# A change to a kernel

A Trainium2 kernel in raw Bass. Each change is traced through the code before it is run; then its result is given, and at the end why.

## The inputs

From the reference program:

~~~python
D_MODEL = 1024
BATCH = 1
SEQ = 256
DEPTH = 2
N_MIXERS = 2
HEAD_DIM = 64
MEM_LEN = 256
MEM_HEADS = 4
MEM_WIDTH = MEM_HEADS * HEAD_DIM
MIX_WIDTH = D_MODEL - MEM_WIDTH
CONV_WIDTH = 31
MOBA_HEADS = MIX_WIDTH // HEAD_DIM
MOBA_BLOCK = 256
MOBA_TOPK = 3
Q_CHUNK = 64
N_GROUPS = 4
EXPERTS_PER_GROUP = 8
EXPERT_TOPK = 2
D_EXPERT = 512
LN_EPS = 1e-5
DEEPNORM_ALPHA = (2 * DEPTH) ** 0.25
DEEPNORM_BETA = (8 * DEPTH) ** -0.25
N_CONV_LAYERS = (DEPTH + 1) // 2
N_MOBA_LAYERS = DEPTH // 2
ROPE_THETA = 10000.0
NORM_EPS = 1e-6
Q_BLOCK = 128
BIG = 1e9
NSA_HEADS = 8
NSA_KV_GROUPS = 2
NSA_HEADS_PER_GROUP = NSA_HEADS // NSA_KV_GROUPS
CMP_BLOCK = 32
CMP_STRIDE = 16
CMP_HIDDEN = 256
SLC_BLOCK = 64
SLC_TOPK = 16
WINDOW = 512
NSA_WIDTH = NSA_HEADS * HEAD_DIM
NSA_KV_WIDTH = NSA_KV_GROUPS * HEAD_DIM
DIFF_HEADS = 4
DIFF_QK_WIDTH = DIFF_HEADS * 2 * HEAD_DIM
DIFF_V_DIM = 2 * HEAD_DIM
DIFF_WIDTH = DIFF_HEADS * DIFF_V_DIM
SGU_CHUNK = 128
SGU_GROUPS = 4
SGU_WIDTH = 512
def setup_inputs(seed=0):
    out = dict(first_inputs(seed))
    for name, value in second_inputs(seed + 1).items():
        if name != "x":
            out[name + "_2"] = value
    return out
def setup_inputs(seed=0):
    import zlib
    import numpy as np
    out = dict(_drawn_inputs(seed))
    spreads = {}
    factors = {'conv_ln_g': 5.135,
     'conv_ln_b': 3.993,
     'b_rg': 7.473,
     'b_re': 5.455,
     'cmp_pos_k_2': 34.195,
     'cmp_pos_v_2': 3.013,
     'diff_lk1_2': 5.392,
     'diff_lk2_2': 22.432,
     'sgu_norm_2': 7.36,
     'b_merge_2': 8.0,
     'diff_subln_2': 2.715}
    for name, (base, spread) in spreads.items():
        noise = np.random.default_rng([zlib.crc32(name.encode()), seed]).standard_normal(out[name].shape)
        drawn = base * np.exp(spread * noise) if base else spread * noise
        out[name] = __import__('jax').numpy.asarray(drawn.astype(out[name].dtype))
    for name, factor in factors.items():
        out[name] = (out[name] * factor).astype(out[name].dtype)
    return out
~~~

## The kernel

This version passes the check below. Parts that the changes do not touch are left out, as marked.

~~~python
import math
import numpy as np
import concourse.bass as bass
from concourse import mybir
from collections import namedtuple
from contextlib import ExitStack
F = mybir.dt.float32
FR = mybir.dt.float32r
I32 = mybir.dt.int32
ACT = mybir.ActivationFunctionType
ALU = mybir.AluOpType
AX = mybir.AxisListType
# ... lines 13 to 15 left out
UNIT = 4096
# ... lines 17 to 46 left out
    at, cols = {}, []
    k = 0
    for name, a in c.items():
        at[name] = (k, a.shape[1])
# ... lines 51 to 53 left out
class Paper:
    def then_inc(self, sem, by=1):
        return self
# ... lines 57 to 61 left out
class Seq:
# ... lines 63 to 71 left out
    def at(self, *key):
        return 0 if self.known is None else self.known[key]
    def has(self, *key):
        return self.known is not None and key in self.known
    def wait_ge(self, sem, value):
        if value > self.seen.get(id(sem), 0):
            self.e.wait_ge(sem, value)
            self.seen[id(sem)] = value
    def own(self, but=0):
        self.wait_ge(self.done, self.n - but)
class Unit:
    def __init__(self, src, a, n, slot, halves=1):
        self.src, self.halves, self.slot = src, halves, slot
        self.before, slot.unit, self.freed, self.after = slot.unit, self, None, None
# ... lines 86 to 88 left out
        for h in range(halves):
            slot.loads[h] += 1
            self.nth.append(slot.loads[h])
class Slot:
    def __init__(self, ap, *landed):
        self.ap, self.landed, self.loads, self.unit = ap, landed, [0, 0], None
class Piece:
    def __init__(self, k, unit, ap, hi, lo, before):
        self.k, self.unit, self.ap, self.before = k, unit, ap, before
        a, n = ap.shape[1], ap.shape[2]
        self.a = a
        self.hi, self.lo = (t[:, 0:a * n].rearrange("p (a n) -> p a n", a=a) for t in (hi, lo))
class Job:
    def __init__(self, tag, q, k, causal, buf, gate=None, lam=None, heads=2):
        self.tag, self.q, self.k, self.causal, self.heads = tag, q, k, causal, heads
        self.gate, self.lam = gate, lam
        self.before, self.value, self.need, self.need_a, self.banks, self.turns = None, None, None, None, None, None
        self.P, self.PT, self.sm, self.nm, self.r4 = buf
    def keys(self, t):
        return 128 * (t + 1) if self.causal else 256
def bc_mid(a, k):
    return a.unsqueeze(1).broadcast_to([a.shape[0], k, a.shape[1]])
def bc_end(a, k):
    return a.unsqueeze(len(a.shape)).broadcast_to([*a.shape, k])
def major(w, n0, n1):
    return w.rearrange("(p c) n -> p c n", p=128)[:, :, n0:n1]
def rows(w, n0, n1):
    return w.rearrange("(c p) n -> p c n", p=128)[:, :, n0:n1]
def two(a):
    return a.rearrange("p (t d) -> p t d", t=2)
def eights(a):
    return a[:, 0:2048].rearrange("p (c t) -> p c t", c=8)
def program(nc, I, out):
    const_at, const_np = constants()
    with ExitStack() as ctx:
        def sem(name):
            return ctx.enter_context(nc.semaphore(name))
        def sb(name, n, dt=F, of=ctx):
            return of.enter_context(nc.sbuf_tensor(name, [128, n], dt))
        def scope(*spec):
# ... lines 129 to 135 stand in the diff
        OVER = ("hot", "hotw", "rows", "rowsin", "g0in", "g0", "g1in", "g1", "u0in", "u0", "u1in", "u1", "silu", "gated",
                "turn", "turned", "d0in", "d0", "d1in", "d1", "y", "back", "added", "rolled", "next")
# ... lines 138 to 147 stand in the diff
        RB = sb("RB", 144)[:, :].rearrange("p (l k n) -> p l k n", l=2, k=2)
        GF = sb("GF", 32)[:, :].rearrange("p (l k c) -> p l k c", l=2, k=2)
        GN = sb("GN", 32)[:, :].rearrange("p (l k c) -> p l k c", l=2, k=2)
        W2 = sb("W2", 512)
        CS = sb("CS", 512)
        FLAG = sb("FLAG", 2, I32)
        NLAM = sb("NLAM", 2)[:, :]
        COS, SIN = CS[:, 0:256], CS[:, 256:512]
        ps = ctx.enter_context(nc.psum_tensor("ps", [128, 8, 512], F))
        banks = [ps[:, i, :] for i in range(8)]
        def C(name):
            k, n = const_at[name]
            return CST[:, k:k + n]
        places = {}
# ... lines 162 to 168 stand in the diff
            return SM[:, k:k + n]
        loads, pieces, feeds = [], [], {}
        turn = [0]
        into = dict(ring=ring)
        def begin(name, pool):
            feeds[name] = [len(pieces), 0]
            into.update(name=name, pool=pool)
        def unit(src, a, n, halves=1):
            u = Unit(src, a, n, into["ring"][turn[0] % len(into["ring"])], halves)
            turn[0] += 1
            loads.extend((u, h) for h in range(u.halves))
            return u
        def cut(u, ap):
            pool = into["pool"]
            hi, lo, before = pool.pop(0)
            pieces.append(Piece(len(pieces), u, ap, hi, lo, before))
            pool.append((hi, lo, pieces[-1]))
            feeds[into["name"]][1] += 1
            u.freed = [(1, ("lo", pieces[-1].k))]
        def dense(src, a, n, by="n"):
            u = unit(src, a, n)
            if a * n <= 2048:
                parts = [u.ap]
            elif by == "a":
                k = (a + 1) // 2
                parts = [u.ap[:, 0:k], u.ap[:, k:a]]
            else:
                parts = [u.ap[:, :, 0:256], u.ap[:, :, 256:n]]
            for ap in parts:
                cut(u, ap)
        def wide(w, lo, hi, by="n"):
            for n in range(lo, hi, 512):
                dense(major(w, n, min(n + 512, hi)), 8, min(512, hi - n), by)
        with ExitStack() as b1:
            GB, MK, MV = (sb(x, n, F, b1) for x, n in (("GB", 2048), ("MK", 1024), ("MV", 512)))
# ... lines 204 to 206 left out
            MIX, MOE = [], []
            for l in range(2):
                AR, XH, XL, YH, YL, *W = scope((f"ARm{l}", 11144, F), *[(f"{x}m{l}", 2048, FR) for x in ("XH", "XL", "YH", "YL")],
                                               *[(f"W{x}m{l}{i}", 2048, FR) for x in "HL" for i in range(2)])
                MIX.append((W, (eights(XH), eights(XL)), (YH, YL), AR))
                begin(f"mix{l}", [(W[i], W[2 + i], None) for i in range(2)])
                if l == 0:
                    kv = unit(major(I["w_mem_kv"], 0, 512), 8, 512, 2)
                    for n in (0, 256):
                        cut(kv, kv.ap[:, :, n:n + 256])
                    w = I["conv_w_in"][0]
                    wide(w, 1536, 1792)
                    both = [unit(major(w, n, n + 512), 8, 512) for n in (0, 768)]
                    for n in (0, 256):
                        for u in both:
                            cut(u, u.ap[:, :, n:n + 256])
                    wide(w, 512, 768)
                    wide(w, 1280, 1536)
                else:
                    w = I["moba_w_in"][0]
                    for n in (2304, 512, 1280, 2048):
                        wide(w, n, n + 256)
                    qkv = [unit(major(w, n, n + 512), 8, 512) for n in (0, 768, 1536)]
                    for n in (0, 256):
                        for u in qkv:
                            cut(u, u.ap[:, :, n:n + 256])
                if l == 0:
                    for n in range(0, 1024, 512):
                        dense(rows(I["w_o"][l], n, n + 512), 8, 512)
                else:
                    both = [unit(rows(I["w_o"][l], n, n + 512), 8, 512) for n in (0, 512)]
# ... lines 238 to 250 stand in the diff
                for n, (pair, q) in enumerate(order):
                    us = []
                    for x in range(2):
                        e = (l, (2 * pair + x) // 8, (2 * pair + x) % 8)
                        if q < 2:
                            src = major(I[("w_gate", "w_up")[q]][e], 0, 512), 8, 512
                        else:
                            src = I["w_down"][e].rearrange("(p c) n -> p c n", p=128), 4, 1024
                        u = Unit(*src, slots[0], 2 if n == 4 or n > 45 else 1)
                        if slots[0] in extra:
                            u.after = (l, extra.index(slots[0]))
                        slots.append(slots.pop(0))
                        u.freed = [(0, ("moe", l, pair, q, h)) for h in range(2)]
                        us.append(u)
                    loads.extend((u, h) for h in range(us[0].halves) for u in us)
                    MU[pair][q] = us
                _, XP = scope((f"over{l}", 5632, F), (f"XP{l}", 2048, F))
                MOE.append((t, MU, two(XP[:, :])))
        CV = [sb(f"C{x}{i}", 2048, FR) for x in "HL" for i in range(2)]
        CV = [(CV[i], CV[2 + i], None) for i in range(2)]
        XTHL = sb("XTHL", 4096, FR)[:, :].rearrange("p (c t) -> p c t", c=8)
        XT = XTHL[:, :, 0:256], XTHL[:, :, 256:512]
        NG1 = sb("NG1", 1024)[:, :]
        DR = sb("DR", 256)[:, :].rearrange("p (t m) -> p t m", t=2)
        B2, RAWS = [], []
        k = turn[0] % 4
        into["ring"], WORK = (ring[k:] + ring[:k])[0:3], (ring[k:] + ring[:k])[3].ap
        turn[0] = 0
        for l in range(2):
            with ExitStack() as m:
                O2 = [sb(f"{x}{l}", 3072, FR, m) for x in ("OH", "OL")]
# ... lines 282 to 286 left out
            w = I["w_in_2"][l]
# ... lines 288 to 290 left out
            for k, n in enumerate(("cmp_k_w1_2", "cmp_v_w1_2")):
                u = unit(I[n][l].rearrange("(j p) n -> p j n", p=128), 16, 256)
# ... lines 293 to 300 left out
            for br in range(3):
                for h in range(2):
                    k = 1024 * br + 512 * h
                    wide(I["w_merge_2"][l], k, k + 512)
                    dense(rows(I["w_branch_%s_2" % "abc"[br]][l], 512 * h, 512 * h + 512), 4, 512)
            for n in range(0, 1024, 512):
                dense(rows(I["w_out_2"][l], n, n + 512), 8, 512, "a")
            begin(f"ffn{l}", CV)
            for n in range(0, D_FF, 512):
                for w in ("w_ffn1_2", "w_ffn3_2"):
                    wide(I[w][l], n, min(n + 512, D_FF))
            w2 = rows(I["w_ffn2_2"][l], 0, 1024)
# ... lines 313 to 319 left out
        def take(key, i=None):
            if i is None:
# ... lines 322 to 324 left out
            if last is not None:
                assert a.known is None or a.has(*last) or v.has(*last), last
# ... lines 327 to 514 left out
        def v_normed(j):
# ... lines 516 to 519 left out
            if j.gate is not None:
                v.own()
                v.e.tensor_tensor(rt, rt, j.gate, ALU.mult).then_inc(dve_done, v.put())
            if j.lam is not None:
                v.own()
                v.e.tensor_scalar(rt[:, :, 1], rt[:, :, 1], j.lam, None, ALU.mult).then_inc(dve_done, v.put())
            v.own()
            for t in range(2):
                ks = j.keys(t)
                if j.lam is not None:
# ... lines 530 to 538 left out
            if j.lam is not None:
# ... lines 540 to 610 left out
                if i:
                    fill(i)
                if i + 2 < n:
                    v_max(jobs[i + 2], range(k - 2, 2))
                if i:
                    out(jobs[i - 1])
        def a_attend(jobs, out=nothing, fill=nothing, begun=False):
            n = len(jobs)
            if not begun:
                a_exp(jobs[0])
            fill(0)
            for i in range(n + 1):
                if i:
                    a_turned(jobs[i - 1])
                if i + 1 < n:
                    a_exp(jobs[i + 1])
                if i:
                    fill(i)
                    out(jobs[i - 1])
        def chain(jobs, value, n=3):
            for i, j in enumerate(jobs):
                j.before, j.value = jobs[i - 2] if i > 1 else None, value[i]
                j.banks, j.turns = (2 * i % n, (2 * i + 1) % n), n
            return jobs
        def buffers(P, PT):
            return [(P[i], PT[i], small(f"sum{i}", 4), small(f"max{i}", 4), small(f"inv{i}", 4)) for i in range(2)]
        def mix_area(l, k, n):
            return MIX[l][3][:, k:k + n]
        MEM = two(mix_area(0, 0, 2048))
        DW = mix_area(0, 9396, 186)
        VR, PR, DWR = mix_area(0, 2048, 128), mix_area(0, 2176, 128), mix_area(0, 2304, 768)
# ... lines 642 to 683 stand in the diff
            def mem_ready(t):
                p.wait_ge(cst_in, 16)
                p.wait_ge(mem_in[t], 16)
            def x_ready(t):
                p.wait_ge(x_in, 16)
            p_transposed("mem", MEM, mem_ready)
            pc = p_piece("mix0", 0)
            p.wait_ge(dve_done, v.at("mem", 1, 4))
            for j in range(2):
                p_feat(("mk", j), pc, j * 128, ms)
            p_transposed("x0", X, x_ready)
            pc = p_piece("mix0", 1)
            for t in range(2):
                p_toks(("mv", t), pc, t, ms)
            b = take(("vec", 0))
            p.wait_ge(vec_in, VEC_IN)
            p.e.transpose(b[:, 0:68], VR[0:68, :], C("ident")[0:68, 0:68])
            p.e.transpose(b[:, 68:132], PR[0:64, :], C("ident")[0:64, 0:64]).then_inc(pe_done, p.put("vec", 0))
            b = take(("vec", 1))
            for j in range(6):
                m = p.e.transpose(b[:, j * 31:j * 31 + 31], DWR[0:31, j * 128:j * 128 + 128], C("ident")[0:31, 0:31])
            m.then_inc(pe_done, p.put("vec", 1))
        def act_memory():
            a.wait_ge(cst_in, 16)
            a.e.activation(EYE, C("ident"), ACT.Copy).then_inc(act_done, a.put())
            a.e.activation(UNSEEN, C("madd"), ACT.Copy).then_inc(act_done, a.put())
# ... lines 710 to 715 stand in the diff
                a.wait_ge(pe_done, p.at("mv", t))
                a.e.activation(MV[:, t, :], tile("mv", t)[:, 0:256], ACT.Copy).then_inc(act_done, a.put("mv", t))
        def dve_memory():
            v_transposed("mem", ms)
            v_next("mix0", 0)
            for j in range(2):
                b = tile("mk", j)
                v.wait_ge(pe_done, p.at("mk", j))
                v.wait_ge(pool_done, g.at("zero mk"))
                v.e.tensor_copy(MK[0:64, j, 0, :], b[0:64, 0:256])
                v.e.tensor_copy(MK[64:128, j, 1, :], b[64:128, 0:256]).then_inc(dve_done, v.put("mk", j))
            v_transposed("x0", MIX[0][1])
            v_next("mix0", 1)
            v.wait_ge(pe_done, p.at("vec", 0))
            v.e.tensor_copy(VT[:, 0:132], tile("vec", 0)[:, 0:132]).then_inc(dve_done, v.put("vec", 0))
            v.wait_ge(pe_done, p.at("vec", 1))
            v.e.tensor_copy(DW, tile("vec", 1)[:, 0:186]).then_inc(dve_done, v.put("vec", 1))
        def dve_router():
            b = mix_area(0, 6836, 288).rearrange("p (c n) -> p c n", c=8)
            v.wait_ge(route_in, ROUTE_IN)
            for l in range(2):
                w = WR[:, 288 * l:288 * l + 288].rearrange("p (c n) -> p c n", c=8)
                v.own()
                v.e.tensor_tensor(b, w, bc_end(GF[:, l, 1, :], 36), ALU.mult).then_inc(dve_done, v.put())
                v.own()
                v.e.tensor_tensor(w, w, bc_end(GF[:, l, 0, :], 36), ALU.mult).then_inc(dve_done, v.put("router", l))
                v.e.reduce_sum(RB[:, l, 1, :], b.rearrange("p c n -> p n c"), AX.X).then_inc(dve_done, v.put())
                v.own()
                v.e.reduce_sum(RB[:, l, 0, :], w.rearrange("p c n -> p n c"),
                               AX.X).then_inc(dve_done, v.put("router parts"))
        def dve_router_sums():
# ... lines 747 to 749 left out
            v.e.tensor_tensor(RB[:, :, 1, :], rb[:, :, 1, :], BR[:, :].rearrange("p (l n) -> p l n", l=2),
# ... lines 751 to 807 left out
        def pe_conv():
            p.wait_ge(dve_done, v.at("x0", 1, 4))
            for s, n in enumerate(U_ORDER):
# ... lines 811 to 815 left out
            for n, (k, j) in enumerate(pe_taps):
# ... lines 817 to 837 left out
            for n, j in enumerate(SUMS):
# ... lines 839 to 844 left out
        def act_conv():
            def diag(n):
# ... lines 847 to 849 left out
                a.wait_ge(dve_done, v.at("vec", 1))
                a.e.activation(DG[:, n % 8, :], C("ident"), ACT.Identity,
                               scale=DWJ[:, j, k:k + 1]).then_inc(act_done, a.put("tap", n))
            for s, n in enumerate(U_ORDER):
# ... lines 854 to 873 left out
            load_gb(I["ln1_g"][0], I["ln1_b"][0])
# ... lines 875 to 880 left out
            for n, j in enumerate(SUMS):
# ... lines 882 to 898 left out
        def dve_conv():
# ... lines 900 to 921 left out
            for s, n in enumerate(U_ORDER):
# ... lines 923 to 944 left out
            for n, (k, j) in enumerate(taps_c):
# ... lines 946 to 1000 left out
        for i, part in enumerate((6, 7, 4, 5, 0, 1, 2, 3)):
            moba_jobs[i].part = part
            moba_jobs[i].need, moba_jobs[i].need_a = (("k", i - 2), ("q", i - 2)) if i > 1 else (None, ("qm", i))
        def pe_moba():
# ... lines 1005 to 1020 left out
            for i in range(8):
                if i < 6:
                    for n, q in enumerate("qk"):
# ... lines 1024 to 1042 left out
        def act_moba():
# ... lines 1044 to 1049 left out
            load_gb(I["ln1_g"][1], I["ln1_b"][1])
# ... lines 1051 to 1126 left out
        def pe_conv_out():
            ys = tuple(eights(t) for t in MIX[0][2])
            for i, (n, t) in enumerate(WO_BEGUN):
# ... lines 1130 to 1149 left out
        def pe_logits(l, t):
            m = moes[l]
            b = take(("logits", l, t))
            for c in range(8):
                if c % 4 == 0:
                    p.wait_ge(act_done, a.at(f"xt{l}", t, c))
                i = p.e.matmul(b[0:36, 0:128], m.wr[:, c, :], m.XT[:, c, t * 128:t * 128 + 128], start=c == 0, stop=c == 7)
# ... lines 1157 to 1236 left out
        for l in range(2):
            m = Moe()
            t, m.units, XP = MOE[l]
# ... lines 1240 to 1255 left out
            m.wr = WR[:, 288 * l:288 * l + 288].rearrange("p (c n) -> p c n", c=8)
# ... lines 1257 to 1272 left out
            assert k + 256 <= 3072
# ... lines 1274 to 1422 left out
        def dve_gather(l, q):
            m = moes[l]
            for c in (0, 4):
                b = tile("xg", l, q, c).rearrange("p (k s) -> p k s", k=2)
                v.wait_ge(pe_done, p.at("xg", l, q, c))
                for k in range(2):
                    v.e.tensor_scalar(m.XG[:, c + k, :], b[:, k, :], GF[:, l, 0, c + k:c + k + 1],
                                      GF[:, l, 1, c + k:c + k + 1], ALU.mult, ALU.add).then_inc(dve_done, v.put("xg", l, q, c))
# ... lines 1431 to 1438 left out
        def act_gather(l, q):
            m = moes[l]
            for c in (2, 6):
                b = tile("xg", l, q, c).rearrange("p (k s) -> p k s", k=2)
                a.wait_ge(pe_done, p.at("xg", l, q, c))
                for k in range(2):
                    a.e.activation(m.XG[:, c + k, :], b[:, k, :], ACT.Identity, bias=GF[:, l, 1, c + k:c + k + 1],
                                   scale=GF[:, l, 0, c + k:c + k + 1]).then_inc(act_done, a.put("xg", l, q, c))
# ... lines 1447 to 1469 left out
            a.e.activation(m.H, tile("up", l, pair, 0), ACT.Silu).then_inc(act_done, a.put("up", l, pair, 0))
# ... lines 1471 to 1474 left out
            v.e.tensor_tensor(m.H, m.H, tile("up", l, pair, 1), ALU.mult).then_inc(dve_done, v.put("up", l, pair, 1))
# ... lines 1476 to 1500 left out
        def pe_last_down(l):
            m = moes[l]
            bs = [[take(("down", l, pair, n), i) for n, i in enumerate(ii)] for pair, ii in ((14, (B_Y0, B_Y1)), (15, (B_G, B_U)))]
# ... lines 1504 to 1600 left out
        def dve_moe(l):
# ... lines 1602 to 1625 left out
                    dve_hot_weights(l, pair // 2 + 1)
                dve_up(l, pair)
                if 0 < pair < 15:
                    dve_back(l, pair - 1, 0)
                if more:
                    dve_gather(l, pair // 2 + 1)
                dve_turn(l, pair)
                if 0 < pair < 15:
                    dve_back(l, pair - 1, 1)
                if more:
                    dve_places(l, pair // 2 + 1)
                if pair < 14:
                    dve_down(l, pair)
                if l == 0 and pair == 3:
                    dve_angles()
            some = over_flag(v, l)
            dve_down(l, 14)
            dve_back(l, 14, 0)
            dve_back(l, 14, 1)
            dve_down(l, 15, (0,))
            dve_down(l, 15, (1,))
            dve_back(l, 15, 0)
            dve_back_stats(0, 0)
            dve_back_stats(1, 0)
            dve_back(l, 15, 1)
            for t in range(2):
                dve_back_stats(t, 1)
            v.own()
            v.name("moe sum", l)
            dve_over(l, some)
            for t in range(2):
# ... lines 1657 to 1679 stand in the diff
            v.own()
            for l in range(2):
                v.e.tensor_scalar(NLAM[:, l:l + 1], NLAM[:, l:l + 1], -(0.8 - 0.6 * math.exp(-0.3 * l)), None,
                                  ALU.add).then_inc(dve_done, v.put())
            ang, kk = SIN, COS
            v.own()
            v.e.tensor_copy(ang, COS.bitcast(I32)).then_inc(dve_done, v.put())
            v.own()
            v.e.tensor_scalar(ang, ang, C("freq"), None, ALU.mult).then_inc(dve_done, v.put())
            v.own()
            v.e.tensor_scalar(kk, ang, 1.0 / (2 * math.pi), 12582912.0, ALU.mult, ALU.add).then_inc(dve_done, v.put())
            v.own()
            v.e.tensor_scalar(kk, kk, -12582912.0, None, ALU.add).then_inc(dve_done, v.put())
            c1 = 6.28125
            c2 = float(np.float32(np.round((2 * math.pi - c1) * 2 ** 20) / 2 ** 20))
            c3 = float(np.float32(2 * math.pi - c1 - c2))
            for c in (c1, c2, c3):
                v.own()
                v.e.scalar_tensor_tensor(ang, kk, -c, ang, ALU.mult, ALU.add).then_inc(dve_done, v.put())
            pi = float(np.nextafter(np.float32(math.pi), np.float32(0)))
            v.own()
            v.e.tensor_scalar(ang, ang, pi, -pi, ALU.min, ALU.max).then_inc(dve_done, v.put())
            v.own()
            v.e.tensor_scalar(kk, ang, math.pi / 2, -2 * math.pi, ALU.is_gt, ALU.mult).then_inc(dve_done, v.put())
            v.own()
            v.e.scalar_tensor_tensor(kk, ang, math.pi / 2, kk, ALU.add, ALU.add).then_inc(dve_done, v.put())
            v.own()
            v.e.tensor_scalar(kk, kk, pi, -pi, ALU.min, ALU.max).then_inc(dve_done, v.put("angles"))
        def act_angles():
            a.wait_ge(dve_done, v.at("lam", 1))
            a.e.activation(small("lam e", 4), small("lam", 4), ACT.Exp).then_inc(act_done, a.put("lam"))
            a.wait_ge(dve_done, v.at("angles"))
            a.e.activation(COS, COS, ACT.Sin).then_inc(act_done, a.put())
            a.e.activation(SIN, SIN, ACT.Sin).then_inc(act_done, a.put("angles"))
# ... lines 1714 to 1719 left out
        for l in range(2):
# ... lines 1721 to 1728 left out
            o.gate, o.up, o.down = (I[w][l].rearrange("g e (p c) n -> (g e) p c n", p=128)
                                    for w in ("w_gate", "w_up", "w_down"))
            overs.append(o)
        def over_flag(s, l):
            s.wait_ge(dve_done, v.at("flag", l))
            return None if s.known is None else s.e.value_load(FLAG[0:1, l:l + 1], min_val=0, max_val=1)
# ... lines 1735 to 1738 left out
        def pe_over(l, some):
            o, m = overs[l], moes[l]
            if p.known is None:
# ... lines 1742 to 1784 left out
        def act_over(l, some):
# ... lines 1786 to 1788 left out
            if a.known is None:
# ... lines 1790 to 1817 left out
        def dve_over(l, some):
            o, m = overs[l], moes[l]
            if v.known is None:
# ... lines 1821 to 1826 left out
            with e.If(some > 0):
                over_ready(e, l)
                for r in range(2):
# ... lines 1830 to 1834 left out
                    with e.Fori(0, 32) as i:
# ... lines 1836 to 1843 left out
                        for c in range(8):
                            e.tensor_scalar(o.XF[:, c, :], banks[c // 4][:, (c % 4) * 128:(c % 4) * 128 + 128],
                                            GF[:, l, 0, c:c + 1], GF[:, l, 1, c:c + 1], ALU.mult, ALU.add)
# ... lines 1847 to 1877 left out
            v.own()
            v.e.scalar_tensor_tensor(s, mv[:, 0:1], mv[:, 0:1], mv[:, 1:2], ALU.mult, ALU.add).then_inc(dve_done, v.put())
            v.own()
            v.e.tensor_scalar(r, s, 1.0, 1e-6, ALU.mult, ALU.add).then_inc(dve_done, v.put("var", tag, t))
        def v_scale(tag, t):
            r = small(f"sd{t}", 1)
            v.wait_ge(act_done, a.at("sd", tag, t))
            v.e.reciprocal(r, r).then_inc(dve_done, v.put())
            v.own()
            v.e.tensor_scalar(DR[:, t, :], C("ident"), r, None, ALU.mult).then_inc(dve_done, v.put("scale", tag, t))
        def p_folded(tag, t):
            sv = X[:, t, :].rearrange("p (d c) -> p c d", c=8)
            for c in range(8):
                k = c - c % 2
                b = tile(tag, k) if t or c % 2 else take((tag, k))
                p.wait_ge(dve_done, v.at("scale", tag, t))
                n = 256 * (c % 2) + 128 * t
                m = p.e.matmul(b[:, n:n + 128], sv[:, c, :], DR[:, t, :], start=True, stop=True)
                if t and c % 2:
                    m.then_inc(pe_done, p.put(tag, k))
        def a_folded(tag, l, k):
            for c0 in range(0, 8, 2):
                a.wait_ge(pe_done, p.at(tag, c0))
                for c in (c0, c0 + 1):
                    a.e.activation(XT[0][:, c, :], tile(tag, c0)[:, 256 * (c % 2):256 * (c % 2) + 256], ACT.Identity, bias=0.0,
                                   scale=GN[:, l, k, c:c + 1]).then_inc(act_done, a.put("hi", tag, c0))
        def v_folded(tag, l, k):
            for c0 in range(0, 8, 2):
                v.wait_ge(act_done, a.at("hi", tag, c0))
                for c in (c0, c0 + 1):
                    v.e.scalar_tensor_tensor(XT[1][:, c, :], tile(tag, c0)[:, 256 * (c % 2):256 * (c % 2) + 256],
# ... lines 1909 to 1914 stand in the diff
                a.e.activation(moes[1].J, X[:, t, :], ACT.Square, bias=0.0, scale=1.0,
                               accum_out=small(f"ss{t}", 1)).then_inc(act_done, a.put("ss", t))
                r = small(f"ms{t}", 1)
                a.wait_ge(dve_done, v.at("var", "begin", t))
                a.e.activation(r, r, ACT.Sqrt).then_inc(act_done, a.put("sd", "begin", t))
            ended(a, "moe", 1)
            a_next("in0", -1)
        def dve_begin(t):
            r = small(f"ms{t}", 1)
            v.wait_ge(act_done, a.at("ss", t))
            v.own()
            v.e.tensor_scalar(r, small(f"ss{t}", 1), 1.0 / 1024, 1e-6, ALU.mult,
                              ALU.add).then_inc(dve_done, v.put("var", "begin", t))
            v.wait_ge(act_done, a.at("sd", "begin", t))
            v.e.reciprocal(r, r).then_inc(dve_done, v.put())
            v.own()
            v.e.tensor_scalar(DR[:, t, :], C("ident"), r, None, ALU.mult).then_inc(dve_done, v.put("scale", "begin", t))
        AREA = [B2[l][1] for l in range(2)]
        def ab(l, k, n):
            return AREA[l][:, k - 3072:k - 3072 + n]
        def pair_buffers(l, last):
            P = [ab(l, 3072 + 1024 * i, 1024).rearrange("p (t h k) -> p t h k", t=2, h=2) for i in range(2)]
            PT = [ab(l, k, 1024).rearrange("p (h k t) -> p h k t", h=2, k=2) for k in (5120, last)]
            return buffers(P, PT)
        B_OUT, B_FILL, B_ROPE = 5, 6, 7
        class Nsa:
            pass
        nsas = []
        for l in range(2):
            n = Nsa()
            n.QR = ab(l, 8192, 1024).rearrange("p (j t) -> p j t", j=4)
# ... lines 1946 to 1963 left out
            n.w2 = [W2[:, 256 * l + 128 * k:256 * l + 128 * k + 128].rearrange("p (c d) -> p c d", c=2) for k in range(2)]
# ... lines 1965 to 1985 left out
        def v_rope(key, raw, dst, tmp, *name):
# ... lines 1987 to 1991 left out
            v.e.tensor_tensor(side(tmp), side(tile(*key)[:, 0:256 * n]), bc_mid(SIN, n),
                              ALU.mult).then_inc(dve_done, v.put(*key))
            v.e.tensor_tensor(side(dst), side(raw), bc_mid(COS, n), ALU.mult).then_inc(dve_done, v.put())
# ... lines 1995 to 2048 left out
                    b = tile("no", l, j.j)
# ... lines 2050 to 2236 left out
                    v_halves(hi, lo, tile("no", l, j.j)[:, 0:256]).then_inc(dve_done, v.put("no", l, j.j))
# ... lines 2238 to 2312 left out
        for l in range(2):
# ... lines 2314 to 2322 left out
            d.jobs = [Job(("diff", l, j), d.QQ[:, j, :], d.KP[:, j], True, buf[j % 2], lam=NLAM[:, l:l + 1], heads=1)
# ... lines 2324 to 2353 left out
        def dve_diff_in(l, i):
            d, f = diffs[l], f"in{l}"
            if i:
# ... lines 2357 to 2359 left out
                else:
                    v.wait_ge(pe_done, p.at("dqk rope", l, q))
                    v.own()
                    v.e.tensor_tensor(d.TMP, tile("dqk rope", l, q)[:, 0:256], SIN,
                                      ALU.mult).then_inc(dve_done, v.put("dqk rope", l, q))
                    v.e.tensor_tensor(d.TMP2, d.RAW[q % 2], COS, ALU.mult).then_inc(dve_done, v.put())
# ... lines 2366 to 2383 left out
        def act_diff(l):
            d, s = diffs[l], sgus[l]
            a.wait_ge(pe_done, p.at("no", l, 3))
            a.e.dma_start(s.WG, I["sgu_w_2"][l].rearrange("g t s -> t g s")).then_inc(sgu_in, 16)
            a.e.dma_start(s.BS, I["sgu_b_2"][l].rearrange("g t -> (g t)").partition_broadcast(128)).then_inc(sgu_in, 16)
            a.e.dma_start(s.NG, I["sgu_norm_2"][l].partition_broadcast(128)).then_inc(sgu_in, 16)
# ... lines 2390 to 2704 left out
        def pe_ffn(l):
            f, w = f"ffn{l}", ffns[l]
            i = 0
            for n, m in enumerate(HALVES):
# ... lines 2709 to 2738 left out
        def act_ffn(l):
            f, w = f"ffn{l}", ffns[l]
            if l:
                a.e.dma_start(NG1, I["final_norm_2"].partition_broadcast(128)).then_inc(gain_in, 16)
            a_folded(f"merge norm{l}", l, 1)
            i = c = 0
            for n, m in enumerate(HALVES):
# ... lines 2746 to 2784 left out
        def dve_ffn(l):
# ... lines 2786 to 2788 left out
            for n, m in enumerate(HALVES):
# ... lines 2790 to 2849 left out
        def act_gb(l):
            a.wait_ge(dve_done, v.at("tokens", l))
            landed(a, moes[l].units[15][2][1], 1)
            load_gb(I["ln2_g"][l], I["ln2_b"][l])
        def act_all():
            a_first_loads()
            act_memory()
            act_conv()
            act_out(0)
            act_moe(0)
            act_moba()
            act_out(1)
            act_moe(1)
            act_begin()
            for l in range(2):
                act_nsa(l)
                act_diff(l)
                act_merge(l)
                act_ffn(l)
        def dve_all():
            dve_memory()
            dve_conv()
            dve_out(0)
            dve_moe(0)
            dve_moba()
            dve_out(1)
            dve_moe(1)
            dve_begin(1)
            v_next("in0", -1)
            for l in range(2):
                dve_nsa(l)
                dve_diff(l)
# ... lines 2882 to 2891 stand in the diff
            for l in range(2):
                pool_nsa(l)
                pool_merge(l)
        def sp_all():
            after = {(l, i): (("wo0", 3, 1), ("wo1", 1, 1))[l] if i else (("u", 11), ("v", 2, 1))[l] for l in range(2)
                     for i in range(4)}
            for k, (u, h) in enumerate(loads):
                y_first_loads(k)
                part = u.parts[h]
                if u.before:
                    ends = u.before.freed
                    for engine, key in ends if u.halves == 1 else [ends[min(h, len(ends) - 1)]]:
                        if engine:
                            y.wait_ge(dve_done, v.at(*key))
                        else:
                            y.wait_ge(pe_done, p.at(*key))
                elif u.after is not None:
                    y.wait_ge(pe_done, p.at(*after[u.after]))
                y.e.dma_start(u.ap[:, part], u.src[:, part]).then_inc(u.slot.landed[h], 16)
            for t in range(2):
                y.wait_ge(dve_done, v.at("final", t))
                y.e.dma_start(out[0, 128 * t:128 * t + 128, :], X[:, t, :]).then_inc(out_done, 16)
            y.wait_ge(out_done, 32)
        def start_over(known):
            nonlocal p, a, v, g, y
            tile_in.clear()
            held.clear()
            spun[0] = 0
            p, a, v, g = (Seq(done, k) for done, k in zip((pe_done, act_done, dve_done, pool_done), known))
            y = Seq(None, {})
        start_over([None] * 4)
        pe_all()
        act_all()
        dve_all()
        pool_all()
        start_over([s.names for s in (p, a, v, g)])
        block = ctx.enter_context(nc.Block())
        @block.tensor
        def _(e):
            p.e = e
            pe_all()
        @block.scalar
        def _(e):
            a.e = e
            act_all()
        @block.vector
        def _(e):
            v.e = e
            dve_all()
        @block.gpsimd
        def _(e):
            g.e = e
            pool_all()
        @block.sync
        def _(e):
            y.e = e
            sp_all()
NAMES = ["x", "mem", "w_mem_kv", "conv_w_in", "conv_dw_w", "conv_dw_b", "conv_ln_g", "conv_ln_b", "moba_w_in", "w_o",
         "ln1_g", "ln1_b", "w_rg", "b_rg", "w_re", "b_re", "w_gate", "w_up", "w_down", "ln2_g", "ln2_b",
         "positions_2", "attn_norm_2", "w_in_2", "cmp_pos_k_2", "cmp_k_w1_2", "cmp_k_w2_2", "cmp_pos_v_2",
         "cmp_v_w1_2", "cmp_v_w2_2", "diff_lq1_2", "diff_lk1_2", "diff_lq2_2", "diff_lk2_2", "diff_subln_2",
         "sgu_norm_2", "sgu_w_2", "sgu_b_2", "w_branch_a_2", "w_branch_b_2", "w_branch_c_2", "w_merge_2",
         "b_merge_2", "w_out_2", "ffn_norm_2", "w_ffn1_2", "w_ffn3_2", "w_ffn2_2", "final_norm_2"]
# ... lines 2955 to 2961 stand in the diff
        arrays[f"in_{name}"] = a
        aps[name] = nc.dram_tensor(f"in_{name}", a.shape, mybir.dt.from_np(a.dtype), kind="ExternalInput").ap()
    out = nc.dram_tensor("out_x", (1, T, D), F, kind="ExternalOutput").ap()
    program(nc, aps, out)
    r = run_bass_kernel_spmd(nc, [arrays], core_ids=[0])
    return r.results[0]["out_x"]
~~~

## The check

Each version is built for the chip and then run in the instruction-level simulator with its race detector on. The run must end, and the outputs must be finite and agree with the reference within bounds. A version can fail by a data race, a semaphore race, a deadlock, NaN or inf, wrong values, a read of memory that it has not written, or a refusal by the build. The simulator fills memory that was never written with NaN and refuses most reads of bytes that still belong to an earlier tile. The race detector takes semaphore waits and drains, with what follows from them, as order. Queue order serves between TensorE's matmuls and transposes, except in the row-tile case below; on another engine it does not order a compute instruction's write after an earlier compute instruction's read, whatever the distance. It also counts as data races, when nothing orders them, two engines on one PSUM bank and 32-partition quadrant, reads included; two matmuls from different row tiles of one tiling mode into one bank and quadrant; and two Pool instructions in which different Q7 cores both read or both write the same 16 partitions, the cores being counted from each operand's start partition. A wait on an engine's compute instruction covers its earlier compute instructions. Most reads of SBUF or PSUM bytes last written under another tensor's name are refused, padding included.

## Change 1, to the kernel above

~~~diff
--- before.py
+++ after.py
@@ -129,7 +129,8 @@
             with ExitStack() as s2:
                 return [sb(name, n, dt, s2) for name, n, dt in spec]
         pe_done, act_done, dve_done, pool_done = (sem(x + "_done") for x in ("pe", "act", "dve", "pool"))
-        cst_in, x_in, vec_in, route_in = (sem(x + "_in") for x in ("cst", "x", "vec", "route"))
+        cst_in, x_in, vec_in, route_in, late_in = (sem(x + "_in") for x in ("cst", "x", "vec", "route", "late"))
+        pos_in = sem("pos_in")
         mem_in = [sem(f"mem{t}_in") for t in range(2)]
         gb_in, lam_in, gain_in, sgu_in = (sem(x + "_in") for x in ("gb", "lam", "gain", "sgu"))
         out_done, over_own = sem("out_done"), sem("over_own")
@@ -138,10 +139,11 @@
         over = {x: sem("over_" + x) for x in OVER}
         ring = [Slot(sb(f"ring{i}", UNIT)[:, :], sem(f"ring{i}_in"), sem(f"ring{i}_in2")) for i in range(4)]
         extra = [Slot(None, sem(f"extra{i}_in"), sem(f"extra{i}_in2")) for i in range(4)]
+        ninth = Slot(sb("ninth", UNIT)[:, :], sem("ninth_in"), sem("ninth_in2"))
         X = two(sb("X", 2048)[:, :])
         CST = sb("CST", const_np.shape[1])
         EYE, MASK, UNSEEN = (sb(x, n, FR)[:, :] for x, n in (("EYE", 128), ("MASK", 128), ("UNSEEN", 64)))
-        SM = sb("SM", 384)
+        SM = sb("SM", 352)
         VT = sb("VT", 132)
         WR = sb("WR", 2 * 8 * 36)
         BR = sb("BR", 72)
@@ -162,7 +164,7 @@
         def small(name, n):
             if name not in places:
                 k = sum(m for _, m in places.values())
-                assert k + n <= 384, "SM is full"
+                assert k + n <= 352, "SM is full"
                 places[name] = (k, n)
             k, m = places[name]
             assert n <= m, name
@@ -238,13 +240,14 @@
                     for c in (4, 0):
                         for u in both:
                             cut(u, u.ap[:, c:c + 4, :])
+                wo_last = loads[-1][0]
                 t = scope((f"XHe{l}", 2048, FR), (f"XLe{l}", 2048, FR), (f"Ge{l}", 512, FR), (f"CTe{l}", 1024, FR),
                           (f"YHe{l}", 1024, FR), (f"YLe{l}", 1024, FR), (f"ARM{l}", 3464, F),
                           *[(f"rx{l}{i}", UNIT, F) for i in range(4)])
                 for i, s in enumerate(extra):
                     s.ap, s.unit = t[7 + i][:, :], None
                 k = turn[0] % 4
-                slots = extra[:1] + ring[k:] + ring[:k] + extra[1:]
+                slots = [ninth] + extra[:1] + ring[k:] + ring[:k] + extra[1:]
                 MU = [[None] * 3 for _ in range(16)]
                 order = [(pair, q) for pair in range(14) for q in range(3)]
                 order += [(14, 0), (14, 1), (15, 0), (15, 1), (14, 2), (15, 2)]
@@ -642,42 +645,53 @@
         def load_gb(gain, bias):
             a.e.dma_start(GB[:, 0, :], gain.partition_broadcast(128)).then_inc(gb_in, 16)
             a.e.dma_start(GB[:, 1, :], bias.partition_broadcast(128)).then_inc(gb_in, 16)
+        VEC_IN, ROUTE_IN, LATE_IN, LAM_IN = 16 * 8, 16 * 12, 16 * 8, 16 * 8
         def a_first_loads():
             a.e.dma_start(CST[:, :], I["cst"]).then_inc(cst_in, 16)
+            for k, name in enumerate(("conv_dw_b", "conv_ln_g", "conv_ln_b")):
+                a.e.dma_start(VR[6 * k:6 * k + 6, :], I[name].rearrange("a (j p) -> (a j) p", p=128)).then_inc(vec_in, 16)
+            a.e.dma_start(VR[18:66, :], I["b_merge_2"].rearrange("l (j p) -> (l j) p", p=128)).then_inc(vec_in, 16)
+            a.e.dma_start(VR[66:68, :], I["diff_subln_2"]).then_inc(vec_in, 16)
+            for k, name in enumerate(("cmp_pos_k_2", "cmp_pos_v_2")):
+                a.e.dma_start(PR[32 * k:32 * k + 32, :],
+                              I[name].rearrange("l (j i) d -> (l j) (i d)", i=2)).then_inc(vec_in, 16)
+            a.e.dma_start(DWR[0:31, :], I["conv_dw_w"][0]).then_inc(vec_in, 16)
+        def a_route_loads():
+            for l in range(2):
+                wr = WR[:, 288 * l:288 * l + 288].rearrange("p (c n) -> p c n", c=8)
+                a.e.dma_start(wr[:, :, 0:4], major(I["w_rg"][l], 0, 4)).then_inc(route_in, 16)
+                a.e.dma_start(wr[:, :, 4:36], major(I["w_re"][l], 0, 32)).then_inc(route_in, 16)
+                a.e.dma_start(BR[:, 36 * l:36 * l + 4], I["b_rg"][l].partition_broadcast(128)).then_inc(route_in, 16)
+                a.e.dma_start(BR[:, 36 * l + 4:36 * l + 36],
+                              I["b_re"][l].partition_broadcast(128)).then_inc(route_in, 16)
+                for k, name in enumerate(("ln1_g", "ln1_b")):
+                    a.e.dma_start(GF[:, l, k, :], I[name][l].rearrange("(p c) -> p c", c=8)).then_inc(route_in, 16)
         def y_first_loads(k):
             if k == 0:
                 for t in range(2):
                     y.e.dma_start(MEM[:, t, :], I["mem"][0, 128 * t:128 * t + 128, :]).then_inc(mem_in[t], 16)
             if k == loads[0][0].halves:
                 y.e.dma_start(X, I["x"][0].rearrange("(t p) d -> p t d", p=128)).then_inc(x_in, 16)
-        VEC_IN = 16 * 8
-        ROUTE_IN = 16 * 20
-        def g_first_loads():
-            for k, name in enumerate(("conv_dw_b", "conv_ln_g", "conv_ln_b")):
-                g.e.dma_start(VR[6 * k:6 * k + 6, :], I[name].rearrange("a (j p) -> (a j) p", p=128)).then_inc(vec_in, 16)
-            g.e.dma_start(VR[18:66, :], I["b_merge_2"].rearrange("l (j p) -> (l j) p", p=128)).then_inc(vec_in, 16)
-            g.e.dma_start(VR[66:68, :], I["diff_subln_2"]).then_inc(vec_in, 16)
-            for k, name in enumerate(("cmp_pos_k_2", "cmp_pos_v_2")):
-                g.e.dma_start(PR[32 * k:32 * k + 32, :],
-                              I[name].rearrange("l (j i) d -> (l j) (i d)", i=2)).then_inc(vec_in, 16)
-            g.e.dma_start(DWR[0:31, :], I["conv_dw_w"][0]).then_inc(vec_in, 16)
-        def g_route_loads():
-            g.wait_ge(x_in, 16)
+            if k == 5:
+                y_lam_loads()
+            if loads[k][0] is MOE[0][1][1][0][0]:
+                y.wait_ge(dve_done, v.at("lam", 1))
+                y.e.dma_start(COS.bitcast(I32), I["positions_2"][0].partition_broadcast(128)).then_inc(pos_in, 16)
+            if loads[k][0] is wo_last:
+                y_late_loads()
+        def y_lam_loads():
             for l in range(2):
-                wr = WR[:, 288 * l:288 * l + 288].rearrange("p (c n) -> p c n", c=8)
-                g.e.dma_start(wr[:, :, 0:4], major(I["w_rg"][l], 0, 4)).then_inc(route_in, 16)
-                g.e.dma_start(wr[:, :, 4:36], major(I["w_re"][l], 0, 32)).then_inc(route_in, 16)
-                g.e.dma_start(BR[:, 36 * l:36 * l + 4], I["b_rg"][l].partition_broadcast(128)).then_inc(route_in, 16)
-                g.e.dma_start(BR[:, 36 * l + 4:36 * l + 36],
-                              I["b_re"][l].partition_broadcast(128)).then_inc(route_in, 16)
-                for k, name in enumerate(("ln1_g", "ln1_b")):
-                    g.e.dma_start(GF[:, l, k, :], I[name][l].rearrange("(p c) -> p c", c=8)).then_inc(route_in, 16)
+                for k, name in enumerate(("diff_lq1_2", "diff_lk1_2", "diff_lq2_2", "diff_lk2_2")):
+                    n = 256 * l + 64 * k
+                    y.e.dma_start(CS[:, n:n + 64], I[name][l].partition_broadcast(128)).then_inc(lam_in, 16)
+        def y_late_loads():
+            for l in range(2):
                 for k, name in enumerate(("attn_norm_2", "ffn_norm_2")):
-                    g.e.dma_start(GN[:, l, k, :], I[name][l].rearrange("(p c) -> p c", c=8)).then_inc(route_in, 16)
+                    y.e.dma_start(GN[:, l, k, :], I[name][l].rearrange("(p c) -> p c", c=8)).then_inc(late_in, 16)
                 for k, name in enumerate(("cmp_k_w2_2", "cmp_v_w2_2")):
                     n = 256 * l + 128 * k
-                    g.e.dma_start(W2[:, n:n + 128].rearrange("p (c d) -> p c d", c=2),
-                                  I[name][l].rearrange("(c p) d -> p c d", p=128)).then_inc(route_in, 16)
+                    y.e.dma_start(W2[:, n:n + 128].rearrange("p (c d) -> p c d", c=2),
+                                  I[name][l].rearrange("(c p) d -> p c d", p=128)).then_inc(late_in, 16)
         HP = mix_area(0, 3584, 1716).rearrange("p (j t) -> p j t", j=6)
         ms = tuple(eights(t) for t in MIX[0][2])
         def pe_memory():
@@ -710,6 +724,8 @@
             a.e.activation(MASK, C("before"), ACT.Copy, scale=NEG).then_inc(act_done, a.put("mask"))
             a_transposed("mem", ms)
             a_next("mix0", 0)
+            a.wait_ge(x_in, 16)
+            a_route_loads()
             a_transposed("x0", MIX[0][1])
             a_next("mix0", 1)
             for t in range(2):
@@ -1657,23 +1673,14 @@
                 v_layer_norm(f"ln2 {l}", t, 32 * (2 * l + 2), 2, X, dve_begin if l and t else None)
                 v.name("moe out", l, t)
             v.name("end", "moe", l)
-        def pool_angles():
-            for l in range(2):
-                if l:
-                    g.wait_ge(dve_done, v.at("lam", 0))
-                else:
-                    g.wait_ge(pe_done, p.at("u", 2))
-                for k, name in enumerate(("diff_lq1_2", "diff_lk1_2", "diff_lq2_2", "diff_lk2_2")):
-                    g.e.dma_start(SIN[:, 64 * k:64 * k + 64], I[name][l].partition_broadcast(128)).then_inc(lam_in, 16)
-            g.e.dma_start(COS.bitcast(I32), I["positions_2"][0].partition_broadcast(128)).then_inc(lam_in, 16)
         def dve_lam(l):
-            lv = SIN.rearrange("p (k q d) -> p k q d", k=2, q=2)
-            v.wait_ge(lam_in, 16 * (9 if l else 4))
+            lv = CS[:, 256 * l:256 * l + 256].rearrange("p (k q d) -> p k q d", k=2, q=2)
+            v.wait_ge(lam_in, LAM_IN)
             v.e.tensor_tensor(lv[:, :, 0, :], lv[:, :, 0, :], lv[:, :, 1, :], ALU.mult).then_inc(dve_done, v.put())
             v.own()
             v.e.reduce_sum(small("lam", 4)[:, 2 * l:2 * l + 2], lv[:, :, 0, :], AX.X).then_inc(dve_done, v.put("lam", l))
         def dve_angles():
-            v.wait_ge(lam_in, 16 * 9)
+            v.wait_ge(pos_in, 16)
             l4 = small("lam e", 4).rearrange("p (l k) -> p l k", k=2)
             v.wait_ge(act_done, a.at("lam"))
             v.e.tensor_tensor(NLAM, l4[:, :, 1], l4[:, :, 0], ALU.subtract).then_inc(dve_done, v.put())
@@ -1909,6 +1916,7 @@
                                              GN[:, l, k, c:c + 1], XT[0][:, c, :].bitcast(F), ALU.mult,
                                              ALU.subtract).then_inc(dve_done, v.put(tag, c0))
         def act_begin():
+            a.wait_ge(late_in, LATE_IN)
             for t in range(2):
                 a.wait_ge(dve_done, v.at("moe out", 1, t))
                 a.own()
@@ -2882,10 +2890,7 @@
                 dve_merge(l)
                 dve_ffn(l)
         def pool_all():
-            g_first_loads()
             pool_memory()
-            g_route_loads()
-            pool_angles()
             pool_out(0)
             pool_moba()
             pool_out(1)
@@ -2955,7 +2960,7 @@
 def kernel(**inputs):
     import concourse.bacc as bacc
     from concourse.bass_utils import run_bass_kernel_spmd
-    nc = bacc.Bacc("TRN2", target_bir_lowering=False, num_devices=1)
+    nc = bacc.Bacc("TRN2", target_bir_lowering=False, num_devices=1, dynamic_dma_scratch_size=256)
     arrays, aps = {}, {}
     for name in NAMES + ["cst"]:
         a = constants()[1] if name == "cst" else np.ascontiguousarray(inputs[name])
~~~

### Trace

1. Hunks in order.
 - Semaphores `late_in` and `pos_in` are added.
 - `ninth` is a new `Slot` of UNIT=4096 fp32 with two semaphores.
 - SM goes from 384 to 352 columns, and the assert in `small` follows.
 - `wo_last` is recorded, and the MoE slot list grows from 8 to 9.
 - First loads move from Pool to ACT (CST, VR, PR, DWR, then WR, BR, GF) and to SP (lambdas, positions, GN, W2).
 - `act_memory` gains a wait on `x_in` and then the route loads.
 - `pool_angles` goes. `dve_lam` reads CS by layer, and `dve_angles` waits on `pos_in`.
 - `act_begin` waits on `late_in`. `pool_all` loses three calls.
 - The builder gets `dynamic_dma_scratch_size=256`.

2. Semaphore counts.
 - VEC_IN: 3 + 1 + 1 + 2 + 1 = 8 DMAs, 128.
 - ROUTE_IN: per layer 2 for WR, 2 for BR, 2 for GF, so 6·2 = 12, 192.
 - LAM_IN: 4·2 = 8, 128.
 - LATE_IN: per layer 2 for GN and 2 for W2, so 8, 128.
 - `pos_in`: 16.
 Each wait asks for the full total of its semaphore, so partial completions of several DMAs cannot satisfy it early. The old `lam_in` waits at 4 of 9 and 9 of 9 become one wait at 8 of 8.

3. Does each SP trigger fire exactly once? `k == 5` does. `MOE[0][1][1][0][0]` is MU[1][0][0] of layer 0, pair 1, q 0. It has order index n=3, and `n == 4 or n > 45` is false, so it has one half and one entry in `loads`. `wo_last` is reassigned for l=1, where `both` are units of one half, so the last entry is both[1], again once. All late loads therefore go out at the second `w_o`. No count is doubled.

4. Lambda and position bytes. The loads write CS[:, 256l+64k : +64]: l=0, k=0..3 fills 0:256 (COS) and l=1 fills 256:512 (SIN). `dve_lam(l)` views CS[:, 256l:256l+256] as k q d = 2·2·64, so the products are lq1·lk1 and lq2·lk2, as before. The position DMA overwrites COS, which layer 0's lambdas used. SP first executes `y.wait_ge(dve_done, v.at("lam", 1))`. If `dve_lam(0)` runs before `dve_lam(1)`, as the old load chain required, that wait covers both reductions. `dve_angles` waits on `pos_in` before copying COS into SIN, and SIN's last reader is earlier on DVE with `v.own()` between.

5. Can SP stall for ever on `lam` 1? It blocks from pair 1's gate weights onwards. DVE would have to need those weights before `dve_lam(1)`. The call site is in lines left out. The lambda loads are issued at k=5, before load 5's own wait, so their data needs nothing later. Only a call after pair 1's work would close a cycle, and no printed line shows one.

6. Slot rotation in the MoE. Unit index i=2n+x now takes slot i mod 9: 0 ninth, 1 extra0, 2..5 the ring, 6..8 extra1..3. First trips: index 0 has `before` None and ninth is not in `extra`, so SP loads it with no wait. Its memory is private and unused, so nothing conflicts. Index 1 waits on ("u", 11) through extra0's `after`. Index 8 (n=4, x=0, two halves) is extra3, with its `after` wait. Index 9 (n=4, x=1) is ninth, with before index 0 and keys ("moe", l, 0, 0, h).

7. Does waiting on a single half remain sufficient? For two-half units SP waits only on ends[h]. Index 9 replaces a gate unit by an up unit of the same shape, and the old order also had a gate before it at n=4. Last trips: n=46 and 47 are indices 92..95, with befores 83..86. The old befores were 84..87, all gate or up of pair 14. Index 83 is n=41, x=1, the down unit of pair 13, which is new. If the down product's h meant output columns instead of chunk rows, key h=0 would not free chunk rows 0:2.

8. That question is settled by an earlier load. Index 91 (n=45, one half) has before index 82, which is n=41, x=0, with the same freed keys ("moe", l, 13, 2, 0) and (…, 1). Being a unit of one half it waits on both, and SP issues it before index 92. So by index 92 both halves of pair 13's down are complete, whatever h means. A middle trip, index 40 over 31, waits on both ends as well. At l=1, ninth's first unit inherits layer 0's last unit there and waits on its keys.

9. Can the longer rotation deadlock? Each load waits for the unit 9 back instead of 8 back, which is earlier in the same use order. The waits only relax, and the ring's chain through `slot.unit` stays intact for the mix of l=1 and the second model.

10. ACT's new wait. `a.wait_ge(x_in, 16)` needs the X DMA at k=2, ahead of any SP load that waits. The route loads touch WR, BR and GF, whose first printed reader `dve_router` waits for ROUTE_IN. VR, PR and DWR are the first contents of ARm0, and PE waits for VEC_IN before transposing. All sources and destinations keep equal dtypes. The Trainium skill's DMA page ties casts and accumulation to GpSimd's queue, and none of these copies does either.

11. GN and W2. `act_begin` waits for LATE_IN before ACT reads GN in `a_folded`. DVE's `v_folded` waits on ACT's "hi", which follows. W2's consumers are left out; in the printed order they belong to `nsa`, after the folded activations that descend from this wait.

12. Removed Pool waits: x_in, ("u", 2) and ("lam", 0). `Seq.seen` is rebuilt each pass, so `wait_ge` re-emits whatever later Pool code requests explicitly. Whether `pool_out` leaned on them silently is in lines left out.

13. Space. The SBUF page gives 229376 bytes active, less scratch. Scratch falls from 16384 to 256, freeing 16128; ninth takes 16384 and SM returns 128, so net use relative to the limit grows by 128. Printed persistent buffers: ring and ninth 81920, X 8192, EYE/MASK/UNSEEN 1280, SM 1408, VT 528, WR 2304, BR 288, RB 576, GF and GN 256, W2 and CS 4096, FLAG and NLAM 16, total 100864. GB, MK, MV add 14336. Either scope adds 110112: 44576 + 65536 for MoE, 44576 + 32768 + 32768 for mix. Sum 225312 against about 229,000, leaving about 3,600 bytes (about 900 columns) for CST, whose width is not printed. The second phase cannot be totalled, nor can SM's names. Printed Pool code issues no DMA after the change, so the small scratch has no printed user; `pool_all` has no `over` call either.

14. Weighing. No printed line gives a fault. The riskiest access is the half-unit reload at index 92 over pair 13's down weights, closed by index 91's wait on both of that unit's keys. What remains is the tight space with SM at 352, then the unseen `dve_lam(1)` position. The forecast is a pass, with a build refusal as the main alternative.

Verdict before the run: it passes the check (chance of passing: 75 in 100).

### Result

The version passed the check.

## Why change 1 passed

A near version failed with a data race:

~~~text
RaceCondition: Single-core race (core 0)
WRITE(CS) without proper synchronization with prior op WRITE(CS) that updates pos_in to 16, but this WRITE only waited on pos_in >= 0. Both are SDMA packets (numbered per (queue, engine) ring, over the whole run, in the order their producers registered them): prior is packets on HWDGE queue of SP (qSPDynamicHW) engines 0,1,2,3,4,5,6,7,8,9,10,11,12,13,14,15 (#26 on engine 0); current is packets on HWDGE queue of SP (qSPDynamicHW) engines 0,1,2,3,4,5,6,7,8,9,10,11,12,13,14,15 (#38 on engine 0): same ring (engine 0), but no packet from #26 up to (not including) #38 carries DMB or WB, and a bit on [cut]
[cut]
~~~

From that version to this one:

~~~diff
--- before.py
+++ after.py
@@ -675,5 +675,5 @@
             if k == 5:
                 y_lam_loads()
-            if loads[k][0].after == (0, 1):
+            if loads[k][0] is MOE[0][1][1][0][0]:
                 y.wait_ge(dve_done, v.at("lam", 1))
                 y.e.dma_start(COS.bitcast(I32), I["positions_2"][0].partition_broadcast(128)).then_inc(pos_in, 16)
~~~

The easiest place to break is the position load in `y_first_loads`. It writes COS and increments `pos_in`, so it must be issued once, after layer 0's lambdas in the same bytes have been read. `if loads[k][0] is MOE[0][1][1][0][0]:` matches a single entry. That unit is order n=3, x=0, index 6, with one half. `y.wait_ge(dve_done, v.at("lam", 1))` comes before the write, and `v.wait_ge(pos_in, 16)` then covers one DMA of 16.

The near version tested `loads[k][0].after == (0, 1)`. The loop sets `u.after` on every unit whose slot is in `extra`, not only on the first. With nine slots, extra1 holds layer 0's indices 6, 15, ... 87, which are ten one-half loads, so ten position DMAs are issued. Index 6 is the first match under both tests; only the repeats differ. The message fits: both sides are WRITE(CS) on SP's queue, and the later one waited only on `pos_in >= 0`.

The deciding rule is in the DMA page and the message: a shared queue does not order one DMA's write after another's; a wait on the first one's completion does. By the code, later copies would also put raw positions back into COS while or after the angles are computed there; the effect on a chip was not run.

The trace in hindsight. The forecast was right. Step 3 decided it: the identity test picks MU[1][0][0], n=3, one half, so `pos_in` receives exactly 16. Step 4 added the lambda wait before the overwrite. One error is in step 1, "First loads move from Pool to ACT (CST, VR, PR, DWR". The CST load is an unchanged line of `a_first_loads` and was on ACT already. Another is in step 9, "The waits only relax". That holds inside the MoE rotation, but 96 units over nine slots leave the ring holding indices 92..95 of layer 0, where eight slots left 89..92, so the first ring loads of the l=1 mix wait for later units than before. Those units still come earlier in the use order, so no cycle follows. Index 91 over 82 and the sum 225312 recount correctly. Steps 5, 12 and 13 rested on left-out lines: the call of `dve_lam(1)`, the body of `pool_out`, and the width of CST with the second phase. The result settles these for the build and simulator only.

To carry over. When a one-time DMA is triggered from inside a load loop, count how many entries satisfy the trigger test: an attribute that every reuse of a slot carries issues the DMA again, and a shared queue does not order the repeated writes.
